# A change to a kernel

A Trainium2 kernel in Tile. Each change is traced through the code before it is run; then its result is given, and at the end why.

## The inputs

From the reference program:

~~~python
D_MODEL = 1024
BATCH = 1
SEQ = 1024
DEPTH = 1
DEC_BATCH = 8
DEC_SEQ = 1
PAST_LEN = 8192
PAGE_SIZE = 128
N_META = 16
D_MIX = D_MODEL
HG_WIDTH = D_MIX // 2
HG_HEAD_DIM = 128
HG_HEADS = HG_WIDTH // HG_HEAD_DIM
HG_CHUNK = 64
SSM_WIDTH = D_MIX - HG_WIDTH
SSM_HEAD_DIM = 64
SSM_HEADS = SSM_WIDTH // SSM_HEAD_DIM
SSM_GROUPS = 2
SSM_STATE = 128
SSM_CHUNK = 128
CONV_WIDTH = 4
CONV_DIM = SSM_WIDTH + 2 * SSM_GROUPS * SSM_STATE
D_FF = 2816
D_IN_PROJ = 4 * HG_WIDTH + SSM_WIDTH + CONV_DIM + SSM_HEADS
SPLITS = (HG_WIDTH, 2 * HG_WIDTH, 3 * HG_WIDTH, 4 * HG_WIDTH,
          4 * HG_WIDTH + SSM_WIDTH, 4 * HG_WIDTH + SSM_WIDTH + CONV_DIM)
EPS = 1e-6
kernel_name = 'hymba_hgrn2_mamba2_macaron_step'
_drawn_inputs = setup_inputs
def setup_inputs(seed: int = 0) -> dict:
    key = jax.random.key(seed)
    ks = jax.random.split(key, 32)
    f32 = jnp.float32
    def nrm(k, shape, scale):
        return scale * jax.random.normal(k, shape, f32)
    L = DEPTH
    dt0 = jnp.exp(jax.random.uniform(ks[20], (L, SSM_HEADS), f32, math.log(1e-3), math.log(1e-1)))
    return {
        'x_prompt': nrm(ks[0], (BATCH, SEQ, D_MODEL), 1.0),
        'x_sample': nrm(ks[1], (DEC_BATCH, DEC_SEQ, D_MODEL), 1.0),
        'state_hgrn': nrm(ks[2], (L, DEC_BATCH, HG_HEADS, HG_HEAD_DIM, HG_HEAD_DIM), 0.3),
        'state_ssm': nrm(ks[3], (L, DEC_BATCH, SSM_HEADS, SSM_HEAD_DIM, SSM_STATE), 0.1),
        'state_conv': nrm(ks[4], (L, DEC_BATCH, CONV_WIDTH - 1, CONV_DIM), 1.0),
        'meta_tokens': nrm(ks[5], (N_META, D_MODEL), 1.0),
        'lb_logits': nrm(ks[6], (L + 1, HG_WIDTH), 0.5),
        'norm_ffn1': 1.0 + nrm(ks[7], (L, D_MODEL), 0.02),
        'w_ffn1_gate': nrm(ks[8], (L, D_MODEL, D_FF), D_MODEL ** -0.5),
        'w_ffn1_up': nrm(ks[9], (L, D_MODEL, D_FF), D_MODEL ** -0.5),
        'w_ffn1_down': nrm(ks[10], (L, D_FF, D_MODEL), D_FF ** -0.5),
        'norm_mix': 1.0 + nrm(ks[11], (L, D_MODEL), 0.02),
        'w_in': nrm(ks[12], (L, D_MODEL, D_IN_PROJ), D_MODEL ** -0.5),
        'hg_norm': 1.0 + nrm(ks[13], (L, HG_WIDTH), 0.02),
        'conv_w': nrm(ks[14], (L, CONV_WIDTH, CONV_DIM), CONV_WIDTH ** -0.5),
        'conv_b': nrm(ks[15], (L, CONV_DIM), 0.01),
        'dt_bias': dt0 + jnp.log(-jnp.expm1(-dt0)),
        'a_log': jnp.log(jax.random.uniform(ks[21], (L, SSM_HEADS), f32, 1.0, 16.0)),
        'd_skip': 1.0 + nrm(ks[16], (L, SSM_HEADS), 0.1),
        'ssm_norm': 1.0 + nrm(ks[17], (L, SSM_WIDTH), 0.02),
        'w_out': nrm(ks[18], (L, D_MIX, D_MODEL), D_MIX ** -0.5),
        'norm_ffn2': 1.0 + nrm(ks[19], (L, D_MODEL), 0.02),
        'w_ffn2_gate': nrm(ks[22], (L, D_MODEL, D_FF), D_MODEL ** -0.5),
        'w_ffn2_up': nrm(ks[23], (L, D_MODEL, D_FF), D_MODEL ** -0.5),
        'w_ffn2_down': nrm(ks[24], (L, D_FF, D_MODEL), D_FF ** -0.5),
        'norm_final': 1.0 + nrm(ks[25], (D_MODEL,), 0.02),
    }
def setup_inputs(seed=0):
    import zlib
    import numpy as np
    out = dict(_drawn_inputs(seed))
    spreads = {}
    factors = {'norm_ffn1': 4.262,
     'hg_norm': 8.0,
     'conv_b': 4.043,
     'ssm_norm': 5.452,
     'norm_ffn2': 8.0,
     'norm_final': 2.804}
    for name, (base, spread) in spreads.items():
        noise = np.random.default_rng([zlib.crc32(name.encode()), seed]).standard_normal(out[name].shape)
        drawn = base * np.exp(spread * noise) if base else spread * noise
        out[name] = __import__('jax').numpy.asarray(drawn.astype(out[name].dtype))
    for name, factor in factors.items():
        out[name] = (out[name] * factor).astype(out[name].dtype)
    return out
~~~

## The kernel

This version passes the check below. Parts that the changes do not touch are left out, as marked.

~~~python
import math
from contextlib import ExitStack
import concourse.bass as bass
import concourse.tile as tile
from concourse import mybir
from concourse.masks import make_identity
from concourse._compat import with_exitstack
F32 = mybir.dt.float32
F32R = mybir.dt.float32r
U8 = mybir.dt.uint8
AF = mybir.ActivationFunctionType
ALU = mybir.AluOpType
PSUM = bass.MemoryType.PSUM
DRAM = bass.MemoryType.DRAM
P = 128
D = 1024
KT = D // P
NM = 16
SEQ = 1024
TP = NM + SEQ
NS = 8
T = TP + NS
DFF = 2816
EPS = 1e-6
Q = T // 4
CHUNKS = [(0, 350), (350, 350), (700, 348)]
TO = T - NM
CHUNKS_O = [(NM, 344), (NM + 344, 344), (NM + 688, 344)]
CW = 350
SW = 1056
# ... lines 31 to 36 left out
class Pack:
    def __init__(self, K, tag="s"):
        self.K = K
        self.tag = tag
        self.left = 0
    def tile(self, shape, dt=F32):
# ... lines 43 to 55 left out
class Core:
    def __init__(self, ctx, tc):
        self.nc = tc.nc
        self.tc = tc
        ent = ctx.enter_context
        self.const = ent(tc.tile_pool(name="const", bufs=1))
        self.wsp = ent(tc.tile_pool(name="wsp", bufs=6))
        self.tmp = ent(tc.tile_pool(name="tmp", bufs=2))
        self.sml = ent(tc.tile_pool(name="sml", bufs=2))
        self.mis = ent(tc.tile_pool(name="mis", bufs=4, space=PSUM))
        self.dram = ent(tc.tile_pool(name="dr", bufs=1, space=DRAM))
        self.big = ent(tc.tile_pool(name="big", bufs=1))
        self.n = 0
        self.junk = None
        self.tokens(T)
        self.banks_ = ent(ExitStack())
        self.banks(1)
    def tokens(self, n):
        self.T, self.Q = n, n // 4
    def banks(self, n):
        self.banks_.close()
        self.acc = self.banks_.enter_context(self.tc.tile_pool(name="acc", bufs=4 // n, space=PSUM))
# ... lines 78 to 83 left out
        c, ps = self.junk
# ... lines 85 to 89 left out
    def slot(self, tag, w=SW, dt=F32):
        t = self.big.tile([P, SW], dt, tag=tag, name=self.uid(tag), bufs=SLOTS[tag])
        return t[:, :w]
    def t(self, w=CW):
        t = self.tmp.tile([P, 2 * Q], F32, tag="t", name=self.uid("t"), bufs=9)
        return t[:, :w]
    def raw(self, w=512):
        t = self.tmp.tile([P, 512], F32, tag="r", name=self.uid("r"), bufs=8)
        return t[:, :w]
    def psum2(self):
        assert self.pairs
        return self.acc.tile([P, 2, 512], F32, tag="acc", name=self.uid("acc"))
    def psum(self):
        assert not self.pairs
        return self.acc.tile([P, 512], F32, tag="acc", name=self.uid("acc"))
    def psm(self):
        return self.mis.tile([P, 512], F32, tag="mis", name=self.uid("mis"))
    def pack(self, tag="s"):
        return Pack(self, tag)
    def ws(self, dt=F32R):
        return self.wsp.tile([P, 1024], dt, tag="ws", name=self.uid("ws"))
    def weights(self, ap):
        n, c = 512 // ap.shape[-1], ap.shape[-1]
        out = []
        for part in [ap[:, b] for b in range(ap.shape[1])] if len(ap.shape) == 4 else [ap[:, k : k + n] for k in range(0, ap.shape[1], n)]:
            raw = self.raw()
# ... lines 116 to 118 left out
    def split_w(self, raw, t=None):
# ... lines 120 to 126 left out
    def mm3(self, ps, whi, wlo, xhi, xlo, first, last, more=False):
        mm = self.nc.tensor.matmul
        mm(ps, whi, xhi, start=first, stop=False, skip_group_check=more)
        mm(ps, whi, xlo, start=False, stop=False, skip_group_check=more)
        mm(ps, wlo, xhi, start=False, stop=last, skip_group_check=more)
    def rstd(self, out, ps, w, after=None):
# ... lines 133 to 140 left out
        nc.scalar.activation(q, ps, AF.Ln, bias=self.eps)
# ... lines 142 to 147 left out
class Rms:
    def __init__(self, K, v, scale):
        self.K, self.v, self.scale = K, v, scale
        self.w = v.shape[1] // 4
    def root(self):
        K, w = self.K, self.w
        nc = K.nc
        ps = K.psm()[:, :w]
# ... lines 156 to 169 left out
    def part(self, i):
        K, w = self.K, self.w
        ps = K.psm()[:, :w]
        K.nc.tensor.matmul(ps, K.ones[1][32 * i : 32 * i + 1], self.r[32 * i : 32 * i + 1], start=True, stop=True)
        return ps, slice(i * w, i * w + w)
class Norm:
    def __init__(self, K, h, spread=None):
        self.K, self.h, self.spread = K, h, spread
        self.rt = {}
        self.sq = {}
        self.newton = {}
# ... lines 181 to 184 left out
    def add(self, k, q):
        K = self.K
        hs = self.h[k][:, q * self.K.Q : q * self.K.Q + self.K.Q]
        if q not in self.sq:
            self.sq[q] = K.t(self.K.Q)
            self.an = K.nc.scalar.activation(self.sq[q], hs, AF.Square)
        else:
            t = K.t(self.K.Q)
            self.an = K.nc.scalar.activation(t, hs, AF.Square)
            K.nc.gpsimd.tensor_add(self.sq[q], self.sq[q], t)
    def begin(self, q, table=True):
        K = self.K
        if not self.spread and q // 2 not in self.rt:
            self.rt[q // 2] = K.t(2 * self.K.Q)
        ps = K.psm()
# ... lines 200 to 206 left out
    def begin_half(self, half):
        K = self.K
        nc = K.nc
        ps = [K.psm()[:, :self.K.Q] for i in range(2)]
# ... lines 211 to 215 left out
        def newton():
            nc.vector.scalar_tensor_tensor(l, r, -1.0, r, ALU.mult, ALU.mult)
            for i in range(2):
                li = l[:, i * self.K.Q : i * self.K.Q + self.K.Q]
                nc.vector.scalar_tensor_tensor(li, ps[i], EPS, li, ALU.add, ALU.mult)
            out = self.spread.tile()[:, half * 2 * self.K.Q : half * 2 * self.K.Q + 2 * self.K.Q]
            nc.vector.scalar_tensor_tensor(out, l, 3.0 * 2.0 ** (-2.0 / 3.0), r, ALU.add, ALU.mult)
        self.newton[half, half] = newton
class Spread:
    def __init__(self, K):
        self.K = K
        self.t = None
    def tile(self):
        if self.t is None:
            self.t = self.K.slot("u", self.K.T)
# ... lines 231 to 233 left out
    def lanes(self, n, cs):
        return self.tile().rearrange("p (c n t) -> p n c t", c=2, n=2)[:, n, cs]
def new_x(K):
    K.xhi, K.xlo = ([K.slot("u", T, F32R) for k in range(KT)] for i in range(2))
def plain_x(K, norm, wcol, q):
    cs = slice(q * K.Q, q * K.Q + K.Q)
    xn = {}
    def job(k):
        if k < KT:
            xn[k] = K.t(K.Q)
            K.nc.vector.scalar_tensor_tensor(xn[k], norm.h[k][:, cs], wcol[:, k : k + 1], norm.r(q), ALU.mult, ALU.mult)
            K.nc.scalar.copy(K.xhi[k][:, cs], xn[k])
# ... lines 246 to 248 left out
ORDER = (1, 6, 2, 5, 7, 3, 4)
class Blocks:
    def __init__(self, K, half):
        self.K, self.half = K, half
        self.b, self.op = {}, {}
    def new(self, p):
        self.b[p] = self.K.slot("u", self.K.T)
# ... lines 256 to 268 left out
    def src(self, p):
        return self.b[7 if p == 12 else p]
    def cast(self, p):
        hi = self.K.slot("u", self.K.T, F32R)
        self.op[p] = hi, None
        self.K.nc.scalar.copy(hi, self.src(p))
    def low(self, p):
        hi = self.op[p][0]
        lo = self.K.slot("u", self.K.T, F32R)
        self.op[p] = hi, lo
        self.K.nc.vector.tensor_sub(lo, self.src(p), hi.bitcast(F32))
def proj(K, wh, wl, evac, chunks=CHUNKS):
    for c0, w in chunks:
        ps = K.psum()[:, :w]
        for k in range(KT):
            K.mm3(ps, wh[k], wl[k], K.xhi[k][:, c0 : c0 + w], K.xlo[k][:, c0 : c0 + w], k == 0, k == KT - 1)
        evac(c0, w, ps)
def proj_first(K, units):
    for c in CHUNKS:
        for wh, wl, evac in units:
            proj(K, wh, wl, evac, (c,))
class Fill:
    def __init__(self, K, units):
        self.K = K
        self.units = units
        self.done = set()
        self.jobs, self.period, self.n = [], 1, 0
        self.steps = self.run()
    def run(self):
        K = self.K
# ... lines 299 to 301 left out
        for i, (name, _, begin, seq) in enumerate(self.units):
# ... lines 303 to 305 left out
            for u, (c0, w) in seq:
                wh, wl = weights[u]
                ps = K.psum()[:, :w]
                for k in range(KT):
                    K.mm3(ps, wh[k], wl[k], K.xhi[k][:, c0 : c0 + w], K.xlo[k][:, c0 : c0 + w], k == 0, k == KT - 1)
                    if k == KT - 1:
                        evs[u](c0, w, ps)
                    yield
            self.done.add(name)
    def __call__(self, n):
        for _ in range(n):
            next(self.steps, None)
            self.n += 1
            if self.jobs and self.n % self.period == 0:
                self.jobs.pop(0)()
    def until(self, name):
        while name not in self.done:
            self(1)
class Steps:
    def __init__(self):
        self.steps = []
        self.at = {}
    def before(self, i, fn):
# ... lines 329 to 334 stand in the diff
                fn()
            mm()
            if post:
                post()
        for i in sorted(self.at):
            for fn in self.at[i]:
                fn()
class Left:
    def __init__(self, K, srcs, n):
        self.K, self.n = K, n
        self.srcs = dict(zip((1, 7, 4, 2), srcs))
        self.raw, self.w = {}, {}
    def load(self, p):
        self.raw[p] = self.K.raw(self.n * P)
        self.K.nc.sync.dma_start(self.raw[p].rearrange("p (k c) -> p k c", k=self.n), self.srcs[p])
    def sum_(self, p):
        x, y, op = {5: (7, 4, ALU.add), 6: (5, 1, ALU.subtract), 7: (1, 7, ALU.subtract), 3: (2, 6, ALU.subtract)}[p]
        if p not in self.raw:
            self.raw[p] = self.K.raw(self.n * P)
        self.K.nc.vector.tensor_tensor(self.raw[p], self.raw[x], self.raw[y], op)
    def hi(self, p):
        self.w[p] = self.K.ws()
        self.K.nc.scalar.copy(self.w[p][:, : self.n * P], self.raw[p])
    def lo(self, p):
        w, t = self.n * P, self.w[p]
        self.K.nc.vector.tensor_sub(t[:, 512 : 512 + w], self.raw[p], t[:, :w].bitcast(F32))
# ... lines 361 to 372 stand in the diff
def product(K, ps, w, op, n, first, last, more=False):
    for k in range(n):
        ks = slice(k * K.Q, k * K.Q + K.Q)
        wh, wl = (w[:, o + k * P : o + k * P + P] for o in (0, 512))
        K.mm3(ps, wh, wl, op[0][:, ks], op[1][:, ks], first and k == 0, last and k == n - 1, more)
class Unit:
    def __init__(self, K, w, ops, n, post):
        self.K, self.w, self.ops, self.n, self.post = K, w, ops, n, post
        self.ps = {}
    def bank(self, p, cs, mis):
        b = {2: 1, 3: 5, 4: 7}.get(p, p)
        if (b, cs) not in self.ps:
            K = self.K
            if len(cs) == 2:
                self.ps[b, cs] = K.psum2()[:, :, :self.K.Q]
            else:
                self.ps[b, cs] = (K.psm() if mis and b == 7 else K.psum())[:, None, :self.K.Q]
        return self.ps[b, cs]
    def step(self, S, p, c, cs, mis=False):
        def mm():
            new = p in (1, 6, 5, 7)
            b = self.bank(p, cs, mis)
            product(self.K, b[:, cs.index(c)], self.w[p], self.ops[c][p], self.n, new, True, not new)
        S.add(mm, (lambda: self.post(p, slice(cs[0], cs[-1] + 1), self.bank(p, cs, mis))) if c == cs[-1] else None)
    def both(self, S):
        for p in ORDER:
            for c in range(2):
                self.step(S, p, c, (0, 1))
def halves(t):
    return t.rearrange("p (c t) -> p c t", c=2)
def pair(K, S, wg, wu, f, ops, spread, hid, late_r, tight, first=None):
    nc = K.nc
    fs = slice(f * P, f * P + P)
    s0 = len(S.steps)
    tm = {}
    left = Left(K, [wg[:, 0:4, fs], wu[:, 0:4, fs], wu[:, 4:8, fs], wg[:, 4:8, fs]], 4)
    def temp(n, cs):
        if n not in tm:
            tm[n] = halves(K.t(2 * K.Q))
        return tm[n][:, cs]
    def times_r(n, i, cs, src=None):
        t = temp(n, cs)
        nc.vector.tensor_mul(t, t if src is None else src, spread.lanes(i, cs))
        return t
    def post(p, cs, b):
        if p == 1:
            nc.scalar.copy(temp("z", cs), b)
        elif p == 6:
            nc.vector.tensor_add(temp("v", cs), b, temp("z", cs))
        elif p == 2 and f == 0:
            nc.scalar.copy(temp("g0", cs), b)
        elif p == 2:
            t = times_r("g0", 0, cs, b)
            nc.scalar.activation(t, t, AF.Silu)
        elif p == 5:
            nc.vector.tensor_add(temp("x", cs), b, temp("v", cs))
        elif p == 7:
            nc.vector.tensor_add(temp("u1", cs), b, temp("x", cs))
        elif p == 3:
            nc.vector.tensor_add(temp("g1", cs), b, temp("v", cs))
# ... lines 433 to 435 left out
            times_r("u1", 1, cs)
        else:
            nc.vector.tensor_add(temp("u0", cs), b, temp("v", cs))
# ... lines 439 to 443 left out
    def silu(n, cs):
        t = times_r(f"g{n}", n, cs)
        nc.scalar.activation(t, t, AF.Silu)
    def product_(n, cs):
        if "h" not in tm:
            tm["h"] = True
            hid.append(K.slot("s", K.T))
        nc.vector.tensor_mul(halves(hid[0][:, n * 2 * K.Q : n * 2 * K.Q + 2 * K.Q])[:, cs], temp(f"g{n}", cs), temp(f"u{n}", cs))
    if not first:
        left.plan(S, s0, int(tight), 3 * int(tight))
        Unit(K, left.w, [o.op for o in ops], 4, post).both(S)
        return
    late = {}
    def post_first(p, cs, b):
        if p == 5:
            late[p] = b
        else:
            post(p, cs, b)
            if p == 6:
                post(5, cs, late[5])
    order = first(S, left)
    unit = Unit(K, left.w, [o.op for o in ops], 4, post_first)
    for ps_ in (order[:6], order[6:]):
        for c in range(2):
            for p in ps_:
                unit.step(S, p, c, (c,), True)
    cs = slice(0, 2)
    for i, (fn, *args) in enumerate(((silu, 0, cs), (silu, 1, cs), (times_r, "u0", 0, cs), (product_, 0, cs), (times_r, "u1", 1, cs), (product_, 1, cs))):
        S.before(s0 + late_r + i, lambda fn=fn, args=args: fn(*args))
class Plain:
    def __init__(self, K, w, ops, spread, hid, keep):
        self.K, self.w, self.ops, self.spread, self.hid, self.keep = K, w, ops, spread, hid, keep
        self.g = [None, None]
        self.u = [None, None]
    def place(self, t, n):
        if t[n] is None:
            if t is self.u and self.keep:
                t[n] = halves(self.box()[:, n * 2 * self.K.Q : n * 2 * self.K.Q + 2 * self.K.Q])
            else:
                t[n] = halves(self.K.t(2 * self.K.Q))
        return t[n]
    def box(self):
        if not self.hid:
            self.hid.append(self.K.slot("s", self.K.T))
        return self.hid[0]
    def add(self, S):
        K = self.K
        left = {1: (1, 7, 0), 12: (1, 7, 1), 2: (2, 4, 0), 3: (2, 4, 1)}
        for c, order in enumerate(((1, 2, 12, 3), (1, 12, 2, 3))):
            ps = {}
            for p in order:
                n = left[p][2]
                for i in range(2):
                    def mm(p=p, i=i, n=n, c=c, ps=ps):
                        if p in (1, 12):
                            ps[i, n] = K.psum()[:, : K.Q]
                        product(K, ps[i, n], self.w.w[left[p][i]], self.ops[c].op[p], 4, p in (1, 12), p in (2, 3))
                    def post(i=i, n=n, c=c, ps=ps):
                        if i == 0:
                            K.nc.scalar.copy(self.place(self.g, n)[:, c], ps[i, n])
                        else:
                            K.nc.vector.tensor_copy(self.place(self.u, n)[:, c], ps[i, n])
                    S.add(mm, post if p in (2, 3) else None)
    def late(self, S, at):
        nc = self.K.nc
        cs = slice(0, 2)
        def silu(n):
            g = self.g[n]
            nc.vector.tensor_mul(g, g, self.spread.lanes(n, cs))
            nc.scalar.activation(g, g, AF.Silu)
        def scale(n):
            u = self.u[n]
            nc.vector.tensor_mul(u, u, self.spread.lanes(n, cs))
        def times(n):
            out = halves(self.box()[:, n * 2 * self.K.Q : n * 2 * self.K.Q + 2 * self.K.Q])
# ... lines 519 to 524 stand in the diff
class Hidden:
# ... lines 526 to 532 stand in the diff
            return hid[n // 2][0][:, n % 2 * 2 * self.K.Q : n % 2 * 2 * self.K.Q + 2 * self.K.Q]
        def val(p):
            return b[p] if p in b else block({1: 0, 12: 1, 2: 2, 3: 3}[p])
        def sub(p, x, y):
            s = {5: 0, 6: 0, 7: 1, 4: 1}[p]
            if s not in t:
                t[s] = K.slot("s", self.K.T)
            o = (p in (6, 4)) * 2 * self.K.Q
            b[p] = t[s][:, o : o + 2 * self.K.Q]
            K.nc.vector.tensor_sub(b[p], val(x), val(y))
        def store(p):
            K.nc.sync.dma_start(self.d[p][:, :, i, :], halves(val(p)))
        ks = (1, 3, 5) if i < FP - 1 else (1, 2, 3)
# ... lines 546 to 552 stand in the diff
        op = [{}, {}]
        def load(g, c):
            i, n = GROUPS[g]
            op[c][g] = K.slot("u", n * self.K.Q, F32R), K.slot("u", n * self.K.Q, F32R)
            K.nc.sync.dma_start(op[c][g][1].bitcast(F32), self.d[p][:, c, i : i + n].rearrange("p n t -> p (n t)"))
        def hi(g, c):
            hi, lo = op[c][g]
            K.nc.scalar.copy(hi, lo.bitcast(F32))
        def lo(g, c):
            hi, lo = op[c][g]
            K.nc.vector.tensor_sub(lo, lo.bitcast(F32), hi.bitcast(F32))
        for (g, c), l, s in zip([(g, c) for g in range(3) for c in range(2)], *at):
            S.before(l, lambda g=g, c=c: load(g, c))
            S.before(s, lambda g=g, c=c: hi(g, c))
            S.before(s + 1, lambda g=g, c=c: lo(g, c))
        return op
def down(K, S, wdv, hidden, src, h, after):
    nc = K.nc
    s0 = len(S.steps)
    hs = []
    sums, w = {}, {}
    def tiles(j):
        for _ in range(2):
            h.append(K.slot("s", K.T))
            hs.append(h[-1].rearrange("p (c n t) -> p c n t", c=2, n=2))
    def residual(o, at):
        box = []
        def load():
            box.append(K.slot("u", K.T))
            for cs, ap in src(o):
                nc.sync.dma_start(box[0][:, cs], ap)
        S.before(at - 8, load)
        S.before(at, lambda: nc.vector.tensor_add(h[o], h[o], box[0]))
    for o in range(KT):
        residual(o, s0 + 74 + 5 * o)
    def pieces(p, j, g, b, tag, late=0):
        i0, n = GROUPS[g]
        raw = {}
        def load(a):
            i, o = {11: (0, 0), 12: (1, 0), 21: (0, 1), 22: (1, 1)}[a]
            raw[a] = K.raw(n * P)
            nc.sync.dma_start(raw[a].rearrange("p (k c) -> p k c", k=n), wdv[:, 2 * i0 + i : 2 * (i0 + n) : 2, (2 * j + o) * P : (2 * j + o) * P + P])
        def val(x):
            return raw[x] if x in raw else sums[j, g]
        def sum_(x, y, op):
            if p == 5:
                if (j % 2, g) == (0, 0):
                    sums["slots"] = [K.slot("u", 1024) for _ in range(3)]
                sums[j, g] = sums["slots"][g][:, j % 2 * 512 : j % 2 * 512 + n * P]
            nc.vector.tensor_tensor(raw[22] if p == 7 else sums[j, g], val(x), val(y), op)
        def hi():
            src = val({1: 11, 7: 22, 4: 22, 2: 12}.get(p, 0))
            w[p, j, g] = K.ws() if tag is None else K.slot(tag, 1024, F32R)
            nc.scalar.copy(w[p, j, g][:, : n * P], src)
            box.append(src)
        def lo():
            t = w[p, j, g]
            nc.vector.tensor_sub(t[:, 512 : 512 + n * P], box[0], t[:, : n * P].bitcast(F32))
# ... lines 611 to 613 left out
        if p in (5, 6, 7, 3):
            x, y = {5: (21, 22), 6: (0, 11), 7: (22, 0), 3: (12, 0)}[p]
            S.before(b - 9, lambda: sum_(x, y, ALU.add if p == 5 else ALU.subtract))
        S.before(b - 8 + late, hi)
        S.before(b - 7 + late, lo)
    def matmuls(p, j, g, c, op, ps):
        product(K, ps, w[p, j, g], op[c][g], GROUPS[g][1], g == 0, g == 2)
    def post(p, j, cs, b):
        if p == 1:
            tiles(j)
            for i in range(2):
                for n in range(2):
                    nc.scalar.mul(hs[2 * j + i][:, cs, n], b, 0.5)
            return
        for i, n in {5: ((0, 1), (1, 1)), 6: ((0, 1), (1, 0), (1, 1)), 7: ((1, 0), (1, 1)), 3: ((0, 1),), 4: ((1, 0),), 2: ((0, 0),)}[p]:
            t = hs[2 * j + i][:, cs, n]
            nc.vector.scalar_tensor_tensor(t, b, 0.5, t, ALU.mult, ALU.add)
        for i, n in {3: ((0, 1), (1, 1)), 4: ((1, 0),), 2: ((0, 0),)}.get(p, ()):
            if then:
                for c in range(cs.start, cs.stop):
                    then(2 * j + i, 2 * c + n)
    for a, p in enumerate(DORDER):
        b = s0 + 24 * a
        if a == 0:
            at = [b + k for k in (-14, -11, -11, -9, -9, -7)], [b + k for k in (-9, -8, -6, -4, -3, -2)]
        else:
            at = [b - 22 + 3 * m for m in range(6)], [b - 16 + k for k in (0, 3, 6, 9, 11, 13)]
        op = hidden.load(S, p, at)
        if a < 6:
            for j in range(KT // 2):
                box = []
                for g in range(3):
                    pieces(p, j, g, b + 6 * j + 2 * g, None)
                    for c in range(2):
                        def mm(p=p, j=j, g=g, c=c, op=op, box=box):
                            if not box:
                                box.append(K.psum2()[:, :, :K.Q])
                            matmuls(p, j, g, c, op, box[0][:, c])
                        S.add(mm, (lambda p=p, j=j, box=box: post(p, j, slice(0, 2), box[0])) if (g, c) == (2, 1) else None)
        else:
# ... lines 654 to 658 left out
            for c in range(2):
                for j in range(KT // 2):
                    box = []
                    for g in range(3):
                        def mm(p=p, j=j, g=g, c=c, op=op, box=box):
                            if not box:
                                box.append((K.psum() if c or j else K.psm())[:, :K.Q])
                            matmuls(p, j, g, c, op, box[0])
                        S.add(mm, (lambda p=p, j=j, c=c, box=box: post(p, j, slice(c, c + 1), box[0][:, None])) if g == 2 else None)
def ffn(K, wg, wu, wd, ops, spread, src, first, after, late_r, plain=False):
    NF = DFF // P
    wgv = wg.rearrange("(k p) c -> p k c", p=P)
    wuv = wu.rearrange("(k p) c -> p k c", p=P)
    wdv = wd.rearrange("(f p) c -> p f c", p=P)
    E = mybir.EngineType
    with K.tc.manual_schedule(engines={E.PE, E.DVE, E.Activation, E.SP}):
        S = Steps()
        S.before(32 if plain else 14, lambda: K.banks(2))
        hidden = Hidden(K)
        if plain:
            hid = [[], []]
            lefts = [Left(K, [w[:, k : k + 4, f * P : f * P + P] for w, k in ((wgv, 0), (wuv, 0), (wuv, 4), (wgv, 4))], 4) for f in range(2)]
            first(S, *lefts)
            for f in range(2):
                p = Plain(K, lefts[f], ops, spread, hid[f], f == 1)
# ... lines 684 to 691 stand in the diff
                e.append(len(S.steps))
            hidden.jobs(S, i, hid, *([late_r + 6, max(late_r + 7, e[1])] if i == 0 else e))
        h = []
        down(K, S, wdv, hidden, src, h, after)
        S.run()
    return h
def constants(K, a):
    nc = K.nc
    cst = K.const
    K.ident = cst.tile([P, P], F32, name="ident")
    make_identity(nc, K.ident)
    K.ones = {}
    for n in (1, D):
        K.ones[n] = cst.tile([P, P], F32, name=f"ones{n}")
        nc.vector.memset(K.ones[n], 1.0 / n)
    K.eps = cst.tile([P, 1], F32, name="eps")
    nc.vector.memset(K.eps, EPS)
    K.lna = cst.tile([P, 1], F32, name="lna")
    nc.vector.memset(K.lna, -math.log(2.0) / 3.0)
def parameters(K, a):
    nc = K.nc
    rows = {"norm_mix": 8, "norm_ffn2": 8, "conv_w": 32, "conv_b": 8, "hg_norm": 4, "ssm_norm": 4, "lb_logits": 8}
    off = {}
    n = 8
    prm = K.t(2 * P)
    nc.scalar.dma_start(prm[:8, P : 2 * P], a["norm_ffn1"].rearrange("l (k p) -> (l k) p", p=P))
    for name, r in rows.items():
        off[name] = (n, r)
        nc.gpsimd.dma_start(prm[n - 8 : n - 8 + r, :P], a[name].rearrange("l (k p) -> (l k) p" if len(a[name].shape) == 2 else "l j (k p) -> (l j k) p", p=P))
        n += r
    first = K.const.tile([P, 8], F32, name="col1")
    K.col = K.const.tile([P, n - 8], F32, name="col")
    K.pc = {name: K.col[:, o - 8 : o - 8 + r] for name, (o, r) in off.items()}
    K.pc["norm_ffn1"] = first
    def columns(dst, src):
        m = src.shape[0]
        ps = K.psm()
        nc.tensor.transpose(ps[:, :m], src, K.ident[:m, :m])
        nc.vector.tensor_copy(dst, ps[:, :m])
    return lambda: columns(first, prm[:8, P : 2 * P]), lambda: columns(K.col, prm[: n - 8, :P])
def constants_mix(K, a):
    nc = K.nc
    cst = K.const
    K.st, K.st0 = K.pack(), K.pack("u")
    K.tri = cst.tile([P, P], F32, name="tri")
    nc.gpsimd.affine_select(K.tri, K.ones[1], pattern=[[1, P]], compare_op=ALU.is_ge, fill=0.0, base=0, channel_multiplier=-1)
    K.mid = cst.tile([P, 32], U8, name="mid")
    for r in range(0, P, 32):
        nc.gpsimd.tensor_copy(K.mid[r : r + 32], K.ident[r : r + 32, r : r + 32])
    K.mask = {}
# ... lines 742 to 745 left out
        on = K.ones[1][:, :64].rearrange("p (b i) -> p b i", i=m)
        nc.gpsimd.affine_select(fv, on, pattern=[[-2 * m, nb], [0, m]], compare_op=ALU.is_ge, fill=0.0, base=0, channel_multiplier=1)
# ... lines 748 to 751 left out
        K.mask[m] = u
# ... lines 753 to 760 left out
    K.lb = cst.tile([P, 4], F32, name="lb")
    K.oml = cst.tile([P, 4], F32, name="oml")
    nc.vector.tensor_mul(K.lb, e[:, 0:4], e[:, 8:12])
    nc.vector.tensor_scalar(K.oml, K.lb, -1.0, 1.0, ALU.mult, ALU.add)
    K.dtb = K.st.tile([P, 8])
    nc.sync.dma_start(K.dtb, a["dt_bias"].to_broadcast([P, 8]))
    K.an = K.st.tile([P, 8])
# ... lines 768 to 770 left out
    K.dcol = K.st.tile([P, 4])
    for hf in range(2):
        nc.sync.dma_start(K.dcol[64 * hf : 64 * hf + 64, :], a["d_skip"].rearrange("l (j f) -> f l j", f=2)[hf].to_broadcast([64, 4]))
    K.sel16 = cst.tile([16, 8], F32, name="sel16")
# ... lines 775 to 778 left out
class Input:
    def __init__(self, K, a, wcol, ops, spread):
        self.K, self.wcol, self.ops, self.spread = K, wcol, ops, spread
        self.a = a
        self.raw = {}
        self.x = {}
        self.tiles = [(2 * Q * c + t0, min(P, 2 * Q - t0)) for c in range(2) for t0 in range(0, 2 * Q, P)]
        self.st = K.sml.tile([P, 3, 10], F32, tag="st0", name="st0", bufs=1)
        K.nc.vector.memset(self.st, 1.0)
        self.d = K.dram.tile([D, T], F32, name="xT")
        self.rest = K.dram.tile([P, KT, 2 * Q - 4 * P], F32, name="xR")
    def load(self, *tiles):
        a = self.a
        parts = [(0, NM, a["meta_tokens"]), (NM, TP, a["x_prompt"][0]), (TP, T, a["x_sample"].rearrange("b s d -> (b s) d"))]
        for i in tiles:
            t0, n = self.tiles[i]
            self.x[i] = self.K.slot("s" if n == P else "u", w=D)[:n]
            for p0, p1, src in parts:
                r0, r1 = max(t0, p0), min(t0 + n, p1)
                if r0 < r1:
                    self.K.nc.sync.dma_start(self.x[i][r0 - t0 : r1 - t0], src[r0 - p0 : r1 - p0])
    def place(self, i):
        K = self.K
        t0, n = self.tiles[i]
        m = 4 if n == P else 8
        ps = {}
# ... lines 805 to 808 left out
        def parts(b):
            src = ps[4 * b // m * m].rearrange("p (k t) -> p k t", t=n) if n == P else ps[0][:, : KT * n].rearrange("p (k t) -> p k t", t=n)[:, 4 * b : 4 * b + 4]
            for q in range(4):
                c0, c1 = max(t0, q * Q), min(t0 + n, q * Q + Q)
                if c0 < c1:
                    yield q, slice(c0 - q * Q, c1 - q * Q), src[:, :, c0 - t0 : c1 - t0]
        def scaled(b):
            for q, cs, src in parts(b):
                w = self.wcol[:, 4 * b : 4 * b + 4, None].broadcast_to([P, 4, cs.stop - cs.start])
                K.nc.vector.tensor_tensor(self.block(b, q)[:, :, cs], src, w, ALU.mult)
        def raw(b):
            if t0 > 2 * Q:
                if b == 0:
                    t = K.t(KT * n)
                    K.nc.scalar.copy(t, ps[0][:, : KT * n])
                    K.nc.sync.dma_start(self.rest, t.rearrange("p (k t) -> p k t", t=n))
                return
            for q, cs, src in parts(b):
                K.nc.scalar.copy(self.raw_block(b, q)[:, :, cs], src)
        return scaled, raw
    def place_k(self, k):
        K = self.K
        nc = K.nc
        ps = K.psm()
# ... lines 833 to 859 left out
        self.K.nc.scalar.activation(self.x[i], self.x[i], AF.Square, accum_out=self.st[:n, 0, i : i + 1])
# ... lines 861 to 869 left out
        K = self.K
# ... lines 871 to 875 left out
        K = self.K
        ps = K.psm()[:, :Q]
# ... lines 878 to 892 left out
def ssm_project(K, a, o):
# ... lines 894 to 904 left out
        ps = K.psum()
# ... lines 906 to 911 left out
    ps = K.psm()
# ... lines 913 to 917 left out
    K.xs = []
    def unit(k):
# ... lines 920 to 941 left out
    proj_first(K, [unit(k) for k in range(3)])
# ... lines 943 to 956 left out
    ps = K.psm()
# ... lines 958 to 961 left out
        return (K.st if name in ("dt", "dta", "cum", "wdec", "ecl") else K.st0).tile([P, 80])
    K.dt = small("dt")
# ... lines 964 to 986 left out
    K.da = da
# ... lines 988 to 992 left out
    K.cum = small("cum")
# ... lines 994 to 998 left out
    K.wdec = small("wdec")
# ... lines 1000 to 1003 left out
    K.ecl = small("ecl")
# ... lines 1005 to 1009 left out
    K.cumd = K.dram.tile([72, P], F32, name="cumd")
# ... lines 1011 to 1024 left out
        cs = slice(t0, t0 + n)
# ... lines 1026 to 1055 left out
        cs = slice(t0, t0 + n)
# ... lines 1057 to 1064 left out
        py = K.psm()
# ... lines 1066 to 1071 left out
        ps = K.psm()
# ... lines 1073 to 1101 left out
    K.y = xs
# ... lines 1103 to 1175 left out
def ssm_norm(K, g, tag, then):
# ... lines 1177 to 1183 left out
    def spread(i):
        ps, cs = rms.part(i)
# ... lines 1186 to 1192 left out
def hgrn_unit(K, a, hd, x, u, later=None):
# ... lines 1194 to 1197 left out
    first = NM if x == "g" else 0
# ... lines 1199 to 1202 left out
        nc.scalar.activation(k, src, AF.Sigmoid, scale=-1.0)
# ... lines 1204 to 1222 left out
def hgrn_scan(K, a, o, hd, u, fill, jobs):
# ... lines 1224 to 1226 left out
        return K.sml.tile([r, w], F32, tag=tag, name=K.uid(tag), bufs=1)
# ... lines 1228 to 1231 left out
        ps = K.psm()
# ... lines 1233 to 1236 left out
    ps = K.psm()
# ... lines 1238 to 1244 left out
    for i, src in enumerate((q, f, kg)):
# ... lines 1246 to 1265 left out
    p8 = small("p8", 16, 16)
# ... lines 1267 to 1273 left out
    ps = K.psm()
# ... lines 1275 to 1279 left out
    def diagonal(ps=ps):
# ... lines 1281 to 1284 left out
    for li, m in enumerate(LEVELS):
        nb = 64 // m
        w = TP if m < 16 else 1024
        ps = K.psm()
# ... lines 1289 to 1297 left out
        else:
# ... lines 1299 to 1303 left out
            def copy(m=m, nb=nb, ps=ps):
                pvm = pd.rearrange("p c (b s i) -> p c b s i", s=2, i=m)[:, :, :, 1]
                nc.vector.copy_predicated(pvm, K.mask[m].rearrange("p (b i) -> p b i", i=m)[:, None].broadcast_to([P, 8, nb, m]), ps[:, :P].rearrange("p (c b i) -> p c b i", c=8, i=m))
                if m == 16:
                    for r in range(0, P, 32):
                        nc.scalar.copy(pv[r : r + 32, :, r : r + 32], pd[r : r + 32])
# ... lines 1310 to 1322 left out
        fn = fp.tile([P, n])
# ... lines 1324 to 1327 left out
        for copy in copies:
# ... lines 1329 to 1341 left out
        ps = K.psm()
# ... lines 1343 to 1346 left out
    ps = K.psm()
# ... lines 1348 to 1350 left out
    ss = K.slot("s", w=1024).rearrange("p (c v) -> p c v", c=8)
    s9 = small("s9", P, P)
    for part in range(3):
# ... lines 1354 to 1397 left out
def hgrn_out(K, hd, pieces, g, tag, then):
    nc = K.nc
    v = K.slot(tag, w=TO)
    for ps, c0, w in pieces:
        cs = slice(c0, c0 + w)
# ... lines 1403 to 1405 left out
    def gate(i):
        ps, cs = rms.part(i)
        nc.vector.tensor_mul(g[:, cs], g[:, cs], ps)
# ... lines 1409 to 1412 left out
def out_proj(K, a, h, part, ops, half, after=None):
    wv = a["w_out"][0].rearrange("(b s k p) c -> s p b k c", p=P, s=2, b=2)[part]
    for u in range(4):
        wh, wl = K.weights(wv[:, :, :, u * 256 : (u + 1) * 256])
        for ot in (2 * u, 2 * u + 1):
            os_ = slice((ot % 2) * P, (ot % 2) * P + P)
            for q in (2 * half, 2 * half + 1):
                cs = slice(q * K.Q, q * K.Q + K.Q)
                ps = K.psum()[:, :K.Q]
                for k in range(4):
                    hi, lo = ops[k]
# ... lines 1424 to 1432 left out
class Final:
    def __init__(self, K, o, h, nf, t0, bank):
        self.K, self.o, self.h, self.nf, self.t0, self.bank = K, o, h, nf, t0, bank
    def begin(self):
        K = self.K
        self.st = K.sml.tile([P, 4], F32, tag="ssq", name=K.uid("ssq"))
        self.yt = K.slot("u", D)
        self.ps = []
# ... lines 1441 to 1457 left out
class LastFinal:
    def __init__(self, K, o, h, nf, t0, n):
        self.K, self.o, self.h, self.nf, self.t0, self.n = K, o, h, nf, t0, n
        self.tiles = [(t0 + c, min(P, n - c)) for c in range(0, n, P)]
# ... lines 1462 to 1464 left out
    def first(self):
        K = self.K
# ... lines 1467 to 1471 left out
        for j, ps in enumerate((K.psum(), K.psum(), K.psm())):
# ... lines 1473 to 1478 left out
    def second(self):
        K, st = self.K, self.st
        self.ps = [K.psum(), K.psum(), K.psm()]
        junk = K.t(3 * P)
        for j, ps in enumerate(self.ps):
            for c, k in enumerate((4, 5, 7)):
                self.transpose(ps, c, k, j)
        for j, ps in enumerate(self.ps):
            n, yt = self.tiles[j][1], self.yt[j]
            K.nc.scalar.activation(junk[:n], ps[:n, : 3 * P], AF.Square, accum_out=st[:n, 1, j : j + 1])
            for c0, c1, f0 in ((0, 256, 512), (256, 384, 896)):
                K.nc.vector.tensor_mul(yt[:n, f0 : f0 + c1 - c0], ps[:n, c0:c1], self.nf[0][:n, f0 : f0 + c1 - c0])
        K.nc.vector.tensor_add(st[:, 0], st[:, 0], st[:, 1])
        K.nc.vector.tensor_scalar(st[:, 0], st[:, 0], 1.0 / D, EPS, ALU.mult, ALU.add)
    def third(self):
        K = self.K
        nc = K.nc
        v, r, q = (self.st[:, i] for i in (0, 3, 4))
        sums = K.psm()[:, :3]
        nc.scalar.activation(self.sq[:, : self.n], self.h[6][:, self.t0 : self.t0 + self.n], AF.Square)
        for j, ps in enumerate(self.ps):
# ... lines 1500 to 1508 left out
        for j, ps in enumerate(self.ps):
# ... lines 1510 to 1517 left out
def body(ctx, tc, a, o):
    nc = tc.nc
    K = Core(ctx, tc)
# ... lines 1521 to 1524 left out
    ops = [Blocks(K, i) for i in range(2)]
    spread = Spread(K)
    x = Input(K, a, wn1, ops, spread)
    def before(S, i, *fns):
        for fn in fns:
            S.before(i, (lambda fn=fn: fn[0](*fn[1:])))
    def first1(S, w, w2):
# ... lines 1532 to 1542 left out
        for i in range(2):
            scaled, raw = x.place(i)
# ... lines 1545 to 1572 left out
        def small(i):
            scaled, raw = x.place(i)
# ... lines 1575 to 1606 left out
    def after1(S, h, e3, e0, e1):
# ... lines 1608 to 1610 left out
        jobs = []
# ... lines 1612 to 1641 left out
    def split_spilled(i):
        hi, lo = K.slot("u", TO, F32R), K.slot("u", TO, F32R)
# ... lines 1644 to 1650 left out
    order = "q0 f0 v0 g0 q1 f1 v1 g1 z0 q2 f2 v2 g2 q3 f3 v3 z1 g3".split()
    raw = ("q0", "f0", "g0", "q1")
    K.y = K.xs[0:4]
    fill = Fill(K, [ssm_gate(K, a, int(n[1])) if n[0] == "z" else hgrn_unit(K, a, int(n[1]), n[0], us[int(n[1])], later if n in raw else None) for n in order])
    kept, opa = [], []
    with K.tc.manual_schedule(engines={mybir.EngineType.PE}):
        ssm_scan(K, a, o, fill)
        fill.until("g0")
        for fn in later[:3]:
            fn()
        jobs = ssm_samples(K, a, o, fill)
# ... lines 1662 to 1689 left out
        for fn in ssm_norm(K, 1, "s", lambda: None):
# ... lines 1691 to 1695 left out
    for fn in hgrn_out(K, 3, pieces, us[3]["g"], "u", lambda: None):
# ... lines 1697 to 1707 left out
    for t in kept:
        hi, lo = K.slot("u", TO, F32R), K.slot("u", TO, F32R)
# ... lines 1710 to 1783 left out
        for t0, bank, at in (
            (3 * P, K.psm, (e3 + 6, e3 + 8, e3 + 9)),
            (6 * P + 8, K.psm, (e3 + 11, e3 + 13, e3 + 14)),
            (7 * P + 8, K.psm, (e3 + 16, e3 + 18, e3 + 19)),
            (0, K.psm, (e0 + 1, e0 + 2, e0 + 3)),
            (P, K.psum, (e0 + 2, e0 + 3, e0 + 4)),
# ... lines 1790 to 1826 left out
    for i, (name, shape) in enumerate(_OUTS):
# ... lines 1828 to 1832 left out
~~~

## The check

Each version is built for the chip and then run in the instruction-level simulator with its race detector on. The run must end, and the outputs must be finite and agree with the reference within bounds. A version can fail by a data race, a semaphore race, a deadlock, NaN or inf, wrong values, a read of memory that it has not written, or a refusal by the build. The simulator fills memory that was never written with NaN and refuses most reads of bytes that still belong to an earlier tile. Tile gives a tile its slot at its first write; tiles of one tag take their slots in the order in which the code first writes them, while other ready work may be reordered; a deadlock over slots is found when the kernel is built.

## Change 1, to the kernel above

~~~diff
--- before.py
+++ after.py
@@ -329,6 +329,9 @@
         self.at.setdefault(max(i, 0), []).append(fn)
     def add(self, mm, post=None):
         self.steps.append((mm, post))
+    def also(self, fn):
+        mm, post = self.steps[-1]
+        self.steps[-1] = (mm, lambda: (post and post(), fn()))
     def run(self):
         for i, (mm, post) in enumerate(self.steps):
             for fn in self.at.pop(i, ()):
@@ -361,12 +364,12 @@
     def split(self, p):
         self.hi(p)
         self.lo(p)
-    def plan(self, S, s0, late, sums):
+    def plan(self, S, s0, late, sums, order=ORDER):
         for ps, ds, fn in (
             ((1, 7, 4, 2), (-11, -11, -10, -10), self.load),
             ((5, 6, 7, 3), [d + sums for d in (-7, -7, -6, -5)], self.sum_),
-            (ORDER, [2 * i - 4 + late for i in range(7)], self.hi),
-            (ORDER, [2 * i - 3 + late for i in range(7)], self.lo),
+            (order, [2 * i - 4 + late for i in range(7)], self.hi),
+            (order, [2 * i - 3 + late for i in range(7)], self.lo),
         ):
             for p, d in zip(ps, ds):
                 S.before(s0 + d, lambda p=p, fn=fn: fn(p))
@@ -519,6 +522,188 @@
             nc.vector.tensor_mul(out, self.g[n], self.u[n])
         for i, (fn, n) in enumerate(((silu, 0), (silu, 1), (scale, 0), (times, 0), (scale, 1), (times, 1))):
             S.before(at + i, lambda fn=fn, n=n: fn(n))
+ORDER2 = (1, 6, 2, 5, 7, 4)
+SUB = (1, 6, 2, 7, 5, 3, 4)
+class SubBlocks:
+    def __init__(self, K, ops):
+        self.K, self.ops = K, ops
+    def jobs(self, S, at):
+        K = self.K
+        nc = K.nc
+        b, hi, lo = {}, {}, {}
+        w = 2 * K.Q
+        def part(t, a):
+            return t[:, a * w : a * w + w]
+        def join(n, a, c):
+            b[n] = K.t(w)
+            h, l = self.ops[c].op[3]
+            nc.vector.tensor_add(b[n], part(h, a).bitcast(F32), part(l, a).bitcast(F32))
+        def sub(n, x, y):
+            nc.vector.tensor_sub(b[n], b[x], b[y])
+        def place(n):
+            s, i = {6: (0, 0), 7: (0, 1), 5: (1, 0), 4: (1, 1)}[n]
+            for d, tags in ((hi, "su"), (lo, "ss")):
+                if s not in d:
+                    d[s] = K.slot(tags[s], 2 * w, F32R)
+            self.op[n] = part(hi[s], i), part(lo[s], i)
+        names = {5: 11, 7: 12, 6: 22, 4: 21}
+        def cast(n):
+            place(n)
+            nc.scalar.copy(self.op[n][0], b[names[n]])
+        def low(n):
+            nc.vector.tensor_sub(self.op[n][1], b[names[n]], self.op[n][0].bitcast(F32))
+        self.op = {}
+        todo = [
+            [(join, 11, 0, 0), (join, 12, 0, 1)],
+            [(sub, 11, 12, 11), (join, 22, 1, 1)],
+            [(sub, 12, 22, 12), (sub, 22, 22, 11), (cast, 6)],
+            [(low, 6), (cast, 7), (join, 21, 1, 0)],
+            [(low, 7), (sub, 21, 21, 22), (cast, 5)],
+            [(low, 5), (cast, 4)],
+            [(low, 4)],
+        ]
+        for i, fns in enumerate(todo):
+            for fn, *args in fns:
+                S.before(at + i, lambda fn=fn, args=args: fn(*args))
+    def right(self, m):
+        if m in self.op:
+            return self.op[m]
+        a, c = {1: (0, 0), 2: (1, 0), 3: (1, 1)}[m]
+        w = 2 * self.K.Q
+        return tuple(t[:, a * w : a * w + w] for t in self.ops[c].op[3])
+class Third:
+    def __init__(self, K, lefts, sub):
+        self.K, self.lefts, self.sub = K, lefts, sub
+        self.w, self.ps = {}, {}
+    def plan(self, S, s1):
+        for d, fn, *args in (
+            (-2, self.sums, 0),
+            (-1, self.sums, 1),
+            (0, self.hi, 0),
+            (1, self.lo, 0),
+            (1, self.hi, 1),
+            (2, self.lo, 1),
+            (2, self.sums, 2),
+            (3, self.hi, 2),
+            (4, self.lo, 2),
+            (5, self.hi, 3),
+            (6, self.lo, 3),
+        ):
+            S.before(s1 + d, lambda fn=fn, args=args: fn(*args))
+    def sums(self, i):
+        x, y = (l.raw[3] for l in self.lefts)
+        sub, add = self.K.nc.vector.tensor_sub, self.K.nc.vector.tensor_add
+        h0, h1 = slice(0, 2 * P), slice(2 * P, 4 * P)
+        if i == 0:
+            self.r = self.K.raw()
+            sub(self.r[:, h0], x[:, h0], y[:, h0])
+            add(y[:, h0], y[:, h0], y[:, h1])
+        elif i == 1:
+            sub(self.r[:, h1], y[:, h0], x[:, h0])
+        else:
+            sub(x[:, h1], x[:, h1], self.r[:, h1])
+    def src(self, i):
+        x, y = (l.raw[3] for l in self.lefts)
+        return {0: x, 1: self.r, 2: y, 3: x[:, 2 * P :]}[i]
+    def hi(self, i):
+        src = self.src(i)
+        self.w[i] = self.K.ws()
+        self.K.nc.scalar.copy(self.w[i][:, : src.shape[1]], src)
+    def lo(self, i):
+        src, t = self.src(i), self.w[i]
+        w = src.shape[1]
+        self.K.nc.vector.tensor_sub(t[:, 512 : 512 + w], src, t[:, :w].bitcast(F32))
+    def mm(self, m):
+        K = self.K
+        t, o = {1: (0, 0), 2: (0, 256), 7: (1, 0), 6: (1, 256), 5: (2, 0), 4: (2, 256), 3: (3, 0)}[m]
+        b = {2: 1, 3: 5, 4: 7}.get(m, m)
+        if b not in self.ps:
+            self.ps[b] = K.psm()[:, : K.Q]
+        x = self.sub.right(m)
+        for k in range(2):
+            ks = slice(k * K.Q, k * K.Q + K.Q)
+            wh, wl = (self.w[t][:, d + o + k * P : d + o + k * P + P] for d in (0, 512))
+            K.mm3(self.ps[b], wh, wl, x[0][:, ks], x[1][:, ks], m == b and k == 0, k == 1, m != b)
+    def post(self, m):
+        K = self.K
+        nc, ps = K.nc, self.ps
+        if m == 1:
+            self.v = halves(K.t(2 * K.Q))
+            nc.scalar.copy(self.v[:, 0], ps[1])
+        elif m == 6:
+            nc.vector.tensor_add(self.v[:, 0], ps[6], self.v[:, 0])
+        elif m == 2:
+            q = K.slot("s", 4 * K.Q)
+            self.q = [halves(q[:, f * 2 * K.Q : f * 2 * K.Q + 2 * K.Q]) for f in range(2)]
+            nc.scalar.copy(self.q[0][:, 0], ps[1])
+        elif m == 5:
+            nc.vector.tensor_add(self.v[:, 1], ps[5], self.v[:, 0])
+            nc.vector.tensor_add(self.q[1][:, 1], ps[7], self.v[:, 1])
+        elif m == 3:
+            nc.vector.tensor_add(self.q[0][:, 1], ps[5], self.v[:, 0])
+        elif m == 4:
+            nc.vector.tensor_add(self.q[1][:, 0], ps[7], self.v[:, 0])
+def two_pairs(K, S, wg, wu, i, ops, spread, hids, sub, tight):
+    nc = K.nc
+    cs = slice(0, 2)
+    s0 = len(S.steps)
+    s1 = s0 + 2 * len(ORDER2)
+    tm = [{}, {}]
+    lefts = []
+    for n in range(2):
+        fs = slice((2 * i + n) * P, (2 * i + n) * P + P)
+        lefts.append(Left(K, [wg[:, 0:4, fs], wu[:, 0:4, fs], wu[:, 4:8, fs], wg[:, 4:8, fs]], 4))
+        late = int(tight and n == 0)
+        lefts[n].plan(S, (s0, s1)[n], late, 3 * late, ORDER2)
+    third = Third(K, lefts, sub)
+    third.plan(S, s1)
+    def temp(f, n):
+        if n not in tm[f]:
+            tm[f][n] = halves(K.t(2 * K.Q))
+        return tm[f][n]
+    def gate(f, n, t, src):
+        nc.vector.tensor_mul(t, src, spread.lanes(n, cs))
+        nc.scalar.activation(t, t, AF.Silu)
+    def out(f, n, u):
+        nc.vector.tensor_mul(u, u, spread.lanes(n, cs))
+        if not hids[f]:
+            hids[f].append(K.slot("s", K.T))
+        nc.vector.tensor_mul(halves(hids[f][0][:, n * 2 * K.Q : n * 2 * K.Q + 2 * K.Q]), temp(f, f"g{n}"), u)
+    def post(f, p, b):
+        if p == 1:
+            nc.scalar.copy(temp(f, "v"), b)
+        elif p == 6:
+            nc.vector.tensor_add(temp(f, "v"), b, temp(f, "v"))
+        elif p == 2:
+            gate(f, 0, temp(f, "g0"), b)
+        elif p == 5:
+            nc.vector.tensor_add(temp(f, "g1"), b, temp(f, "v"))
+        elif p == 7:
+            nc.vector.tensor_add(temp(f, "u1"), b, temp(f, "g1"))
+        elif p == 4:
+            u = temp(f, "v")
+            nc.vector.tensor_add(u, b, u)
+            out(f, 0, u)
+    def second(f):
+        g = temp(f, "g1")
+        nc.vector.tensor_add(g, g, third.q[f])
+        gate(f, 1, g, g)
+    def third_step(m):
+        third.mm(m)
+        third.post(m)
+    for f in range(2):
+        unit = Unit(K, lefts[f].w, [o.op for o in ops], 4, lambda p, cs, b, f=f: post(f, p, b))
+        for p in ORDER2:
+            for c in range(2):
+                j = len(S.steps) - s1
+                unit.step(S, p, c, (0, 1))
+                if 3 <= j < 10:
+                    S.also(lambda m=SUB[j - 3]: third_step(m))
+    S.before(s1 + 9, lambda: second(0))
+    S.before(s1 + 10, lambda: out(0, 1, temp(0, "u1")))
+    S.before(s1 + 11, lambda: second(1))
+    S.before(s1 + 12, lambda: out(1, 1, temp(1, "u1")))
+    return s1 + 10, s1 + 12, -7
 FP = DFF // P // 2
 DORDER = (1, 5, 6, 7, 3, 4, 2)
 GROUPS = [(0, 4), (4, 4), (8, 3)]
@@ -526,7 +711,7 @@
     def __init__(self, K):
         self.K = K
         self.d = {p: K.dram.tile([P, 2, FP, self.K.Q], F32, name=K.uid("hd")) for p in ORDER}
-    def jobs(self, S, i, hid, e0, e1):
+    def jobs(self, S, i, hid, e0, e1, first=2):
         K = self.K
         t, b = {}, {}
         def block(n):
@@ -546,7 +731,7 @@
         for at, args in zip((e0 + 1, *(e1 + k for k in ks)), ((5, 12, 1), (6, 3, 5), (7, 3, 12), (4, 2, 6))):
             S.before(at, lambda args=args: sub(*args))
             S.before(at + 2, lambda p=args[0]: store(p))
-        for at, p in ((e0 + 2, 1), (e1 + 1, 3), (e1 + 2, 2)):
+        for at, p in ((e0 + first, 1), (e1 + 1, 3), (e1 + 2, 2)):
             S.before(at, lambda p=p: store(p))
     def load(self, S, p, at):
         K = self.K
@@ -684,8 +869,14 @@
                 p.add(S)
                 p.late(S, late_r + 6 * f)
             hidden.jobs(S, 0, hid, late_r + 6, late_r + 12)
+        sub = SubBlocks(K, ops)
+        sub.jobs(S, late_r + (9 if plain else 14))
         for i in range(int(plain), NF // 2):
             hid, e = [], []
+            if i > 0:
+                hid = [[], []]
+                hidden.jobs(S, i, hid, *two_pairs(K, S, wgv, wuv, i, ops, spread, hid, sub, i == 1))
+                continue
             for f in (2 * i, 2 * i + 1):
                 hid.append([])
                 pair(K, S, wgv, wuv, f, ops, spread, hid[-1], late_r, f == (2 if plain else 1), first if f == 0 else None)
~~~

### Trace

1. The diff, hunk by hunk.
- `Steps.also`: appends a callable to the post of the last step.
- `Left.plan`: takes `order`; with `ORDER2` no `hi`/`lo` is made for p=3, while `sum_(3)` still writes `raw[3]`.
- `SubBlocks`: four `K.t(2Q)` temps (tag "t", 9 bufs), one "u" slot and three "s" slots as F32R, read from `ops[c].op[3]`.
- `Third`: one `K.raw()` (tag "r", 8 bufs), four `K.ws()` (6 bufs), four `K.psm()` banks (tag "mis", 4 bufs), one "t" tile, one "s" slot.
- `two_pairs`: 24 steps per pair of f, "acc" `psum2` tiles, temps v, g0, g1, u1 per f.
- `Hidden.jobs`: `first` moves the store of p=1.
- `ffn`: creates `SubBlocks`; every i>0 goes through `two_pairs`.

2. Outer algebra. In `pair`, bank 5 later takes product 3: g1 = P1+P6+P5+P3 and u1 = P7+P5+P6+P1. In the new `post`: v = P1+P6, g0 = P1+P2, g1 = P5+v, u1 = P7+g1, u0 = (P7+P4)+v, and `second` adds `third.q[f]`. Steps relative to s1: f=0 has p=7 post at -3; f=1 has p=5 at j=7, p=7 at j=9, `second(1)` before step 11. So u1 reads g1 before g1 is modified. The in-place v is read by p=5 before p=4 overwrites it. The outer values agree provided q[f] = P3.

3. Inner algebra. With x = lefts[0].raw[3], y = lefts[1].raw[3], halves h0 (k 0,1) and h1 (k 2,3): A11=x0, A12=x1, A21=y0, A22=y1. `join(n,a,c)` gives B11=(a0,c0), B12=(a0,c1), B21=(a1,c0), B22=(a1,c1), since `product` slices op by `k*Q` and c picks `ops[c]`.
- `sums(0)`: r0 = A11-A21 (S3), y0 = A21+A22 (S1). `sums(1)`: r1 = S1-A11 (S2). `sums(2)`: x1 = A12-S2 (S4).
- b[11] = B12-B11 (T1), b[12] = B22-B12 (T3), b[22] = B22-T1 (T2), b[21] = B21-T2.
- `names`: 5 to T1, 7 to T3, 6 to T2, 4 to B21-T2.
- `mm` table: 1 = A11·B11, 2 = A12·B21, 6 = S2·T2, 7 = S3·T3, 5 = S1·T1, 4 = A22·(B21-T2), 3 = S4·B22.
- q[0][:,0] = M1+M2 = C11. q[0][:,1] = M5+M3+v0 = C12. q[1][:,1] = M7+M5+v0 = C22. q[1][:,0] = M7+M4+v0.
- C21 expands: M1+M6+M7 = A21B11 + A22(B22-B12+B11) and A22·(B21-T2) removes the bracket and adds A22B21. Result A21B11+A22B21.

4. Does `sums(2)` destroy A12 before w[0] holds it? `hi(0)` stands at d=0, `lo(0)` at d=1, `sums(2)` at d=2. At d=2 the list has `lo(1)` first, reading r, which is unmodified. Is y written at d=-2? `lefts[1].plan` puts `sum_(3)` at s1-5 (late is 0 for n=1); lefts[0] at s0-5 or s0-2. Both precede s1-2.

5. PSUM groups. SUB at j=3..9: 1, 6, 2, 7, 5, 3, 4. Banks 1, 6, 7, 5 are four `psm` tiles, each with `start` only when `m == b and k == 0`. Products 2, 3, 4 add with `more` true, the same form as `Unit.step`. Each group has its own bank, so no second start clears foreign bits; the Trainium skill, "PSUM — Partial Sum Buffer", allows a synchronised read of a partial sum. Bank 1 last read is at j=5, bank 6 at j=4, bank 5 at j=8, bank 7 at j=9. Peak live is bank 7 and bank 5, two of four. Width Q is 262 (or 258), under 512.

6. Weight readiness: m=1 at j=3 needs w0 (lo at d=1), m=6 at j=4 needs w1 (d=2), m=5 at j=7 needs w2 (d=4), m=3 at j=8 needs w3 (d=6). w3 holds 256 columns hi at 0 and lo at 512, read at `d + 0 + k*P`, inside the written range.

7. Tag "ws", 6 bufs. Left tile i is written at base+2i-4 and last read at base+2i+1, so three are live when the next is written. Relative to s1: lefts[1] tiles live L0 [-4,1], L1 [-2,3], L2 [0,5], L3 [2,7], L4 [4,9], L5 [6,11]; next lefts[0] from 8, 10. Third: w0 [0,5], w1 [1,6], w2 [3,9], w3 [5,8].
- step 3: L1 L2 L3 w0 w1 w2 = 6.
- step 4: L2 L3 L4 w0 w1 w2 = 6.
- step 5: L2 L3 L4 w0 w1 w2 and w3 = 7.

8. Does the seventh tile close a cycle? `hi(3)` on ScalarE is traced before step 5 and needs a release of L2 or w0. L2 is last read by the matmuls of step 5 (p=2, c=1). Those matmuls write the psum2 tile of bank 1, taken at j=0. On PE they follow `third_step(6)` of j=4, which needs w1, and the start on bank 6 of "mis". None of this waits on a ScalarE instruction after `hi(3)`: the earlier ScalarE items (`hi` L4 at 4, `copy v` of m=1 at 3) precede it. The step 5 matmuls accumulate into bank 1 after `nc.scalar.copy(temp(f,"v"), b)` of j=1, already issued. So L2 frees and `hi(3)` proceeds, a stall only. Step 6: L3 L4 w1 w2 w3 L5 = 6 after w0 is read at j=5 by m=2, which precedes on PE and needs only its bank. Step 8: L4 L5 w2 w3 and one new = 5.

9. Tag "t", 9 bufs. At s1: f=0 holds g1, u1 (v, g0 end at -1). f=1 adds v (1), third.v (3), g0 (5), g1 (7), u1 (9): 7 at step 9. Next pair adds v at 13 after all but none remain past 12. Peak 7. `SubBlocks` adds four for seven steps; what else is live there depends on `late_r`, whose value is left out.

10. Tag "r", 8 bufs. `sum_` reuses raw[7]; a Left holds 1,7,4,2,5,6,3 = 7 tiles. lefts[1] loads four at -11,-10 while lefts[0] holds raw3 (now until d=6), raw5, raw7, raw4, raw2: at -11 (lefts[0] step 1) raw1 and raw6 are done, raw2 frees at lo s0+1. Count at -10: raw3,5,7,4 + 4 = 8. At -7: lefts[0] raw5, raw7 done (lo at s0+3, s0+5), raw4 until s0+7; new raw5, raw6 join. `before` order at s0+5 puts lefts[0] lo first. Count: raw3, raw4, four loads, two sums = 8. At -5, raw4 frees first, raw3' makes 8. At -2: lefts[1] raw1 freed at -3, r makes 8. At s1+1 the next loads: x, y, r, raw2 (lo at 1), 5, 7, 4 = 7; waits on SP are met by earlier-traced reads. Tight but acyclic. With late=1 for i=1, raw4 frees at -4, one step after `sum_(3)` at -5 on VectorE: at -5 live are raw3, raw4, raw1', 7', 4', 2', 5', 6' = 8, and raw3' is a ninth. Check -7: lefts[0] raw7 lo is then at s0+6 = -6, so at -7 live are raw3, raw7, raw4, four loads, raw5' = 8, and `sum_(6)` needs a ninth. Every release needs a later VectorE instruction: lo(7) at -6, lo(4) at -4, and raw1' is read by `sum_(6)` itself. VectorE is under `manual_schedule`, so the queue keeps this order.

11. Recheck of step 10 for `i == 1`: lefts[0] hi at s0+2i-3, lo at s0+2i-2; ORDER2 index 4 is p=7, lo at s0+6; s1-7 = s0+5. raw3 used to free early in ORDER, now is held. raw5' at s0+5 follows lo(5) at s0+4. Nine tiles against `bufs=8`, with `sum_(6)` at the VectorE head and lo(7) behind it.

12. Remaining: `first=-7` stores block 0 at s1+3, written at s1-1. `SLOTS` is left out, so "s" and "u" cannot be summed. The values are right; the "r" slot cycle at i=1 exists on every schedule that keeps VectorE order, and the build should report it as a deadlock.

Verdict before the run: it deadlocks (chance of passing: 27 in 100).

### Result

The version deadlocked.

~~~text
DeadlockException: Deadlock detected!
Tile p8_1520_12035 (needed by I-12036, InstMemset from kernel.py::1458) is waiting for a slot of tag 'p8' of pool 'sml' (bufs=1); all of that tag's slots are held by p8_1367_10934.
Tile r_166_1059 (needed by I-1060, InstTensorTensor from kernel.py::357) is waiting for a slot of tag 'r' of pool 'tmp' (bufs=8); all of that tag's slots are held by r_126_753, r_128_769, r_150_928, r_155_983, r_156_985, r_159_1006, r_160_1008, r_165_1057.
Tile acc_174_1119 (needed by I-1120, InstMatmult from kernel.py::129) is waiting for a slot of tag 'acc' of pool 'acc' (bufs=2); all of that tag's slots are held by acc_152_964, acc_168_1079.
If the tiles on a line above must be live at the same time, raise bufs= for their tag or give some of them another tag.
  line 2020, in kernel: with _tile.TileContext(nc) as tc:
~~~

## Trying a fix

Steps 10 and 11 found this. `r_166_1059` is the ninth tile of tag 'r', requested by `sum_(6)` just after `r_165_1057`, raw 5 of `lefts[1]`; `bufs=8`. The 'acc' wait follows from the blocked VectorE queue. `sum_(6)` must come after the `lo(7)` of `lefts[0]`.

~~~diff
--- before.py
+++ after.py
@@ -655,5 +655,5 @@
         lefts.append(Left(K, [wg[:, 0:4, fs], wu[:, 0:4, fs], wu[:, 4:8, fs], wg[:, 4:8, fs]], 4))
         late = int(tight and n == 0)
-        lefts[n].plan(S, (s0, s1)[n], late, 3 * late, ORDER2)
+        lefts[n].plan(S, (s0, s1)[n], late, 3 * late + int(tight and n == 1), ORDER2)
     third = Third(K, lefts, sub)
     third.plan(S, s1)
~~~

In the tight unit the sums of `lefts[1]` move to s1-6, -6, -5 and -4. `lo(7)` and `lo(4)` of `lefts[0]` are planned first at -6 and -4, so live 'r' tiles peak at 8 at both points and again when `Third` takes its tile at -2. `hi(6)` at -2 still finds its sum. The risk is a second fault hidden so far: tags "s", "u" or "t", whose totals rest on `SLOTS` and `late_r`, or `sml` tag 'p8'. Chance of passing: 62 in 100.

The patched version passed the check.

The pass confirms the cause and settles the risks that the forecast left open on `SLOTS`, `late_r` and the `sml` tag 'p8': the 'p8' wait in the message was not a second fault, since no line for that tag was changed. The patch cures the fault for the check; it was not run on a chip. It gives up one step of lead for the four sums of `lefts[1]` at `i == 1`, in both kinds of `ffn` call. "must come after" holds for `bufs=8` only: a ninth slot would also let `sum_(6)` start. No other printed line needs the same shift.

## Why change 1 failed

Where a queue is kept in the code's order, a tile that waits for a slot can be written only if some holder is released without the waiting instruction's own queue moving on. Here the queue is VectorE's, kept in the code's order by `manual_schedule`, which lists `E.DVE`.

In `pair`, plans stood 14 steps apart. The sums of the next `Left` therefore began at s0+7, after the tight `lo(7)` at s0+6. `s1 = s0 + 2 * len(ORDER2)` made it 12 steps and put them at s0+5.

On a chip. The build stops while the instructions are being ordered, so no program exists and nothing reaches a chip.

The trace in hindsight. Steps 10 and 11 decided it.

Step 10, "waits on SP are met by earlier-traced reads", is false: the fourth load at s1+2 is a ninth tile and waits for `lo(5)` at s1+3, a stall only.

Step 11, "raw3 used to free early in ORDER", holds only against the new plan, which keeps `raw[3]` until s1+6. It does not explain this overflow: with `late` its `lo` stood at s0+8, after the next sums at s0+7, so it was live at those sums in `pair` too. The 12-step spacing is what changed.

In the patched version `sum_(3)` stands at -4, behind the `lo(4)` planned first at that step, so the tight unit has no overflow there either. The pass bears out the stall that step 8 read in the seventh "ws" tile, the algebra of steps 2 and 3, and the "t", "s" and "u" totals, which steps 9 and 12 left open on `late_r` and `SLOTS`.

To carry over. When a manually scheduled plan is shortened or one offset is shifted, count the live tiles of each tag at every allocation, including the specially shifted trip. Where the count exceeds `bufs`, check whether every release sits behind the allocating instruction, on the same engine or through the waits of other engines.
